# A change to a kernel

A Trainium2 kernel in raw Bass. Each change is traced through the code before it is run; then its result is given, and at the end why.

## The inputs

From the reference program:

~~~python
D_MODEL = 1024
BATCH = 1
SEQ = 256
DEPTH = 1
GRID_W = 64
CTX_LEN = 256
N_MOD = 6
NORM_EPS = 1e-6
MIX_WIDTH = D_MODEL
RET_HEADS = 4
RET_WIDTH = MIX_WIDTH // 2
RET_DV = RET_WIDTH // RET_HEADS
RET_DK = RET_DV // 2
RET_CHUNK = 128
DIFF_HEADS = 4
DIFF_WIDTH = MIX_WIDTH - RET_WIDTH
DIFF_DV = DIFF_WIDTH // DIFF_HEADS
DIFF_D = DIFF_DV // 2
Q_BLOCK = 128
ROPE_DIM = RET_DK
ROPE_BASE = 10000.0
RET_QK_COLS = RET_HEADS * RET_DK
IN_SPLITS = (RET_QK_COLS, 2 * RET_QK_COLS, 2 * RET_QK_COLS + RET_WIDTH, 2 * RET_QK_COLS + 2 * RET_WIDTH, 2 * RET_QK_COLS + 2 * RET_WIDTH + DIFF_WIDTH, 2 * RET_QK_COLS + 2 * RET_WIDTH + 2 * DIFF_WIDTH)
IN_COLS = 2 * RET_QK_COLS + 2 * RET_WIDTH + 3 * DIFF_WIDTH
PEER_HEADS = 8
PEER_NKEYS = 128
PEER_N_EXPERTS = PEER_NKEYS * PEER_NKEYS
PEER_QDIM = 256
PEER_HALF = PEER_QDIM // 2
PEER_TOPK = 16
PEER_BLOCK = 128
D_PLE = 256
D_MIX = 2 * D_MODEL
GM_WIDTH = D_MIX // 2
GM_HEADS = 8
GM_HEAD_DIM = GM_WIDTH // GM_HEADS
def setup_inputs(seed=0):
    out = dict(first_inputs(seed))
    for name, value in second_inputs(seed + 1).items():
        if name != "x":
            out[name + "_2"] = value
    return out
def setup_inputs(seed=0):
    import zlib
    import numpy as np
    out = dict(_drawn_inputs(seed))
    spreads = {}
    factors = {'norm1_g': 8.0,
     'norm2_g': 8.0,
     'ret_norm_g': 8.0,
     'diff_qk_norm_g': 8.0,
     'diff_lambda': 5.666,
     'diff_norm_g': 31.422,
     'peer_w_query': 3.233,
     'peer_sub_keys': 3.243,
     'peer_u': 3.617,
     'peer_v': 3.233,
     'gm_ln_g_2': 91.11,
     'gm_ln_b_2': 200.0,
     'conv_b_2': 29.878,
     'ple_norm_2': 200.0,
     'ple_b_gate_2': 200.0,
     'ffn1_norm_2': 8.0,
     'mix_norm_2': 4.573,
     'gm_b_s_2': 28.2,
     'gm_out_norm_2': 8.0,
     'dt_bias_2': 3.046,
     'a_log_2': 4.511,
     'd_skip_2': 52.971,
     'ssm_norm_2': 8.0,
     'ffn2_norm_2': 8.0,
     'p_2': 2.884,
     'ple_w_gate_2': 4.152,
     'ple_w_proj_2': 2.893}
    for name, (base, spread) in spreads.items():
        noise = np.random.default_rng([zlib.crc32(name.encode()), seed]).standard_normal(out[name].shape)
        drawn = base * np.exp(spread * noise) if base else spread * noise
        out[name] = __import__('jax').numpy.asarray(drawn.astype(out[name].dtype))
    for name, factor in factors.items():
        out[name] = (out[name] * factor).astype(out[name].dtype)
    return out
~~~

## The kernel

This version passes the check below. Parts that the changes do not touch are left out, as marked.

~~~python
from contextlib import ExitStack
import numpy as np
import concourse.bass as bass
from concourse import mybir
F32 = mybir.dt.float32
F32R = mybir.dt.float32r
BF16 = mybir.dt.bfloat16
U32 = mybir.dt.uint32
ALU = mybir.AluOpType
ACT = mybir.ActivationFunctionType
AXX = mybir.AxisListType.X
MUL, ADD, SUB, MAX, MIN, EQ = ALU.mult, ALU.add, ALU.subtract, ALU.max, ALU.min, ALU.is_equal
# ... lines 13 to 17 left out
HF = CH // 2
NH = 4
AHEAD = 3
# ... lines 21 to 29 left out
def offsets(spec):
    at, out = 0, {}
# ... lines 32 to 36 left out
ROFF, NROW = offsets(ROWS)
# ... lines 38 to 41 left out
    def wait_ge(self, sem, value):
        if self.passed.get(sem.name, 0) < value:
            self.passed[sem.name] = value
            self.e.wait_ge(sem, value)
# ... lines 46 to 48 left out
    def did(self, ins, sem=None):
        sem = self.own if sem is None else sem
        self.given[sem.name] = self.given.get(sem.name, 0) + 1
        self.prev = (sem, self.given[sem.name])
        return ins.then_inc(sem, 1)
def bc(ap, axis, n):
    a = ap.unsqueeze(axis)
# ... lines 56 to 63 stand in the diff
    j = h - (2 * NU - NG)
    return range(16 * j // NG, 16 * (j + 1) // NG) if j >= 0 else range(0)
PEER_U, PEER_V = {}, {}
def peer_order():
    order = [("u", c) for c in range(NU)]
# ... lines 69 to 72 left out
    return order
for _n, (_k, _c) in enumerate(peer_order()):
    (PEER_U if _k == "u" else PEER_V)[_c] = U_PEER + 2 * _n
def ffn_at(base, c):
# ... lines 77 to 168 stand in the diff
    while n < min(split + AHEAD + (u in ORD), len(SPLIT)):
        needed = range(u, 2 * (SPLIT[n] // 2 - NRAW) + 2)
        if any(w < U_OUT1 and HALVES[w][0] == "mod" for w in needed):
# ... lines 172 to 174 left out
REACH = [reach(u) if u <= U_OUT1 else min(ORD[u] + AHEAD + 1, len(SPLIT)) for u in range(U_END)]
def win_tables():
    evac, n = {}, 0
# ... lines 178 to 188 left out
    return max([WIN_EVAC[q, j] for q in range(p) for j in tiles_of(GROUPS[q]) if win_bank(q, j) == bank], default=0)
# ... lines 190 to 196 stand in the diff
def turned_at(j, i, k):
    return 16 * j + 8 * i + k + 1
# ... lines 199 to 205 stand in the diff
            return es.enter_context(nc.sbuf_tensor(name, [128, *shape], dt))
        def sem(name):
            return es.enter_context(nc.semaphore(name))
        PB = [es.enter_context(nc.psum_tensor(f"pb{i}", [128, 512], F32)) for i in range(8)]
# ... lines 210 to 212 left out
        HX = sb("HX", 2, 8, 256, dt=F32R)
        HC = sb("HC", 2, 8, 256, dt=F32R)
        cols = sb("cols", NCOL)
        rows = sb("rows", NROW)
        x = sb("x", 2, 1024)
        x_keep = nc.dram_tensor("x_keep", (128, 2048), F32).ap()
        modT = sb("modT", 48, 2)
        sm = sb("sm", 64)
        fsc = sb("fsc", 3, 256)
        AW = 26000
        ar = sb("ar", AW)
        def col(name):
            return cols[:, COFF[name][0]:COFF[name][1]]
# ... lines 226 to 228 left out
        class Arena:
            def __init__(self, at=0):
                self.at = at
            def get(self, *shape, dt=None):
                n = 1
                for s in shape:
                    n *= s
                v = ar[:, self.at:self.at + n]
                self.at += n
                assert self.at <= AW, self.at
                if dt is not None:
                    v = v.bitcast(dt)
                if len(shape) == 2:
                    v = v.rearrange("p (a b) -> p a b", a=shape[0])
                if len(shape) == 3:
                    v = v.rearrange("p (a b c) -> p a b c", a=shape[0], b=shape[1])
                return v
        s_v, s_a, s_p = sem("s_v"), sem("s_a"), sem("s_p")
        s_rows, s_cols, s_x, s_dist = sem("s_rows"), sem("s_cols"), sem("s_x"), sem("s_dist")
        s_big, s_gw, s_pt, s_out = sem("s_big"), sem("s_gw"), sem("s_pt"), sem("s_out")
        s_raw = [sem(f"s_raw{i}") for i in range(NRAW)]
        s_hi, s_lov, s_lop, s_used, s_keys = (sem("s_hi"), sem("s_lov"), sem("s_lop"), sem("s_used"),
                                              sem("s_keys"))
        s_std = sem("s_std")
        s_tr, s_f, s_fh, s_fl = sem("s_tr"), sem("s_f"), sem("s_fh"), sem("s_fl")
        s_nd, s_nt, s_nf, s_nh, s_nl, s_eps = (sem("s_nd"), sem("s_nt"), sem("s_nf"), sem("s_nh"), sem("s_nl"),
                                               sem("s_eps"))
        s_t0 = sem("s_t0")
# ... lines 257 to 262 stand in the diff
            sem("s_win"), sem("s_wev"), sem("s_sqk"), sem("s_qn"), sem("s_qs"), sem("s_qk"), sem("s_rk"), sem("s_ht"),
# ... lines 264 to 290 left out
        def landed(u):
            n = u // 2
            return s_raw[n % NRAW], 16 * (n // NRAW + 1)
# ... lines 294 to 297 left out
        def used(u):
            return ORD[u] + 1
        def read(u):
# ... lines 301 to 307 stand in the diff
            pair = (w_hi[:, ORD[u] % NH, :], w_lo[:, ORD[u] % NH, :])
            return pair if pat is None else [p.rearrange(pat, **kw) for p in pair]
        a1 = Arena()
        ctx = a1.get(2, 1024)
# ... lines 312 to 314 left out
        msk = a1.get(4, 1024)
        kTd = a1.get(4, 512)
        PT = a1.get(2, 1024)
        yv = a1.get(2, 1024)
        dist = a1.get(4, 512)
# ... lines 320 to 327 left out
        crow_ctx, scr, junk = msk[:, 0, :], msk[:, 1, :], msk[:, 2, :]
# ... lines 329 to 336 left out
        rs = sm[:, 58:62]
        epsc = sm[:, 56:57]
        part, root_ = sb_[:, 0:2], sb_[:, 2:4]
# ... lines 340 to 346 stand in the diff
        s1, s2 = yv[:, 0, 0:512], yv[:, 1, 0:512]
        r8 = sa[:, 0:8]
        sqk = [PT[:, 0, 0:512], PT[:, 0, 512:1024]]
        dg4 = PT[:, 1, 0:512].rearrange("p (i t) -> p i t", i=4)
# ... lines 351 to 471 left out
        def hl(k, i):
            return [HX[:, s_, k, i * 128:(i + 1) * 128] for s_ in range(2)]
        def cl(k, i):
            return [cat[k // 8][:, s_, k % 8, i * 128:(i + 1) * 128] for s_ in range(2)]
# ... lines 476 to 486 stand in the diff
            k = n - TB_U
            H_ = cat[k // 8]
            return H_[:, 0, k % 8, :], H_[:, 1, k % 8, :], col("catg")[:, k:k + 1], None
# ... lines 490 to 501 left out
        def bank_of(n):
            for first, banks in ((TB_Y, (4, 5, 6, 7)), (TB_U, (4, 5, 6, 7)), (TB_RET, (4, 5)),
                                 (TB_DIFF, (6, 7))):
                if n >= first:
# ... lines 506 to 523 stand in the diff
                    e.dma_start(skeep, keys_d).then_inc(s_keys, 16)
                if n == U_QUERY // 2 + 4:
                    e.wait_ge(s_res, result(N_PEER, 1, 1))
                    e.dma_start(x_keep, x[:, :, :].rearrange("p i d -> p (i d)")).then_inc(s_xkeep, 16)
# ... lines 528 to 533 stand in the diff
                e.dma_start(raw[:, n % NRAW, :], wall[n]).then_inc(s_raw[n % NRAW], 16)
            for i in range(2):
                for hf in range(2):
                    s_ = slice(hf * 512, (hf + 1) * 512)
                    e.wait_ge(s_fin, 2 * i + hf + 1)
                    e.dma_start(out_d[i * 128:(i + 1) * 128, s_], gt[:, i, s_]).then_inc(s_out, 16)
            e.wait_ge(s_out, 64)
        def tensor_program(e):
            t = Engine(e, s_used)
            def mm(o, l, r, start, stop):
                return e.matmul(o, l, r, start=start, stop=stop, skip_group_check=True)
# ... lines 545 to 548 left out
            def block(n, src, nt=2):
                b, old = bank_of(n)
                if old is not None:
                    t.wait_ge(s_fl, old + 1)
                for i in range(nt):
                    ins = e.transpose(PB[b][:, i * 128:(i + 1) * 128], src(i), ident)
                t.did(ins, s_tr)
            def mod_block(n):
                u = HALF_OF["mod", n]
# ... lines 558 to 583 stand in the diff
                    i0 = (i % 2) * 128
                    for kk in range(2):
                        k = 2 * hh + kk
                        ins = mm3(o, [src[:, s_, k, i0:i0 + 128] for s_ in range(2)], [v_[:, kk, c0:512] for v_ in wv],
# ... lines 588 to 592 left out
            def head_turn(bank, srcs):
                for j, s_ in enumerate(srcs):
                    ins = e.transpose(PB[bank][:, j * 128:(j + 1) * 128], s_, ident)
                t.did(ins, s_ht)
            for name, n, *more in FRONT:
# ... lines 598 to 616 stand in the diff
# ... lines 617 to 698 left out
            def turn_rows(j, i):
                t.wait_ge(s_res, result(j, i, 1))
                t.wait_ge(s_nd, 4 + 2 * j + i + 1)
# ... lines 702 to 725 left out
            def row_of(first, ones, dg, banks):
                for k in range(8):
                    yield
                    t.wait_ge(s_dg, first + k + 1)
                    t.did(mm(PB[banks[k // 4]][:, (k % 4) * 128:(k % 4 + 1) * 128], ones, dg[:, k % 2, :], True, True),
                          s_row)
            def row1():
                t.wait_ge(s_ones, 1)
                t.wait_ge(s_fl, TB_RET)
# ... lines 735 to 970 left out
            def y_blocks():
                t.wait_ge(s_yn, 4)
                t.wait_ge(s_fl, TB_Y)
# ... lines 974 to 989 left out
        def scalar_program(e):
            a = Engine(e, s_a)
            made = 0
            def act(out, in_, func, scale=1.0, bias=None, acc=None, sig=None, free=False):
                if not free:
                    a.settle()
                kw = {} if bias is None else {"bias": bias}
# ... lines 997 to 1005 stand in the diff
                        a.wait_ge(s_used, made - NH + 1)
                    act(w_hi[:, made % NH, :], raw_half(w), ACT.Copy, sig=s_hi)
                    made += 1
            def high(n):
                hi, _, gain, shift = block_of(n)
                if shift is None:
# ... lines 1012 to 1018 stand in the diff
                act(t1, t1, ACT.Exp, scale=-1.0, sig=s_spa)
                a.wait_ge(s_sp, 2 * n + 2)
                act(t3, t2, ACT.Ln, sig=s_spa)
            def halves_squared(j, i, scr_):
                for hf in range(2):
                    a.wait_ge(s_res, result(j, i, hf))
                    act(scr_, x[:, i, hf * 512:(hf + 1) * 512], ACT.Square, scale=1.0 / 32,
                        acc=rs[:, 2 * i + hf:2 * i + hf + 1])
# ... lines 1027 to 1032 left out
            def highs(j, i, ks=range(8)):
                for k in ks:
                    if j == N_PEER:
                        if k % 2:
# ... lines 1037 to 1039 left out
                            act(scaled4[:, k % 4, :], norm_bank(j, i, k), ACT.Identity, scale=G2[:, k:k + 1],
                                bias=modT[:, 24 + k, 0:1])
# ... lines 1042 to 1065 left out
            a.wait_ge(s_cols, 16)
            act(c2, c2, ACT.Silu, sig=s_c2)
# ... lines 1068 to 1078 stand in the diff
                if name == "gammas":
# ... lines 1080 to 1092 stand in the diff
                    for i in tiles_of(g):
# ... lines 1094 to 1098 left out
                        src = PB[2][:, 256 * (i == 2):256 + 256 * (i == 2)] if narrow else PB[i][:, :]
# ... lines 1100 to 1136 left out
                elif name == "mask":
                    lf, lb = lg[:, n:n + 1], lg[:, 4 + n:5 + n]
                    a.wait_ge(s_dist, 16)
                    a.wait_ge(s_mk, 2 * n + 1)
                    act(msk[:, n, 0:512], mtmp[0], ACT.Exp)
                    act(msk[:, n, 512:1024], dist[:, 2, :], ACT.Exp, scale=lf)
                    if n:
                        a.wait_ge(s_mk, 2 * n)
# ... lines 1145 to 1170 left out
            for c in range(8):
                for m in range(2):
                    ahead(U_QUERY + 2 * c + m)
                a.wait_ge(s_used, used(U_QUERY + 2 * c + 1))
# ... lines 1175 to 1227 left out
            def ffn(base, n0):
                def gate_up(c):
# ... lines 1230 to 1232 left out
                    a.wait_ge(s_used, used(at[0] + 1))
# ... lines 1234 to 1303 left out
            for gi, (dst, f) in enumerate([(m_v, ACT.Gelu), (m_v, ACT.Gelu), (m_u, ACT.Gelu), (m_u, ACT.Gelu),
# ... lines 1305 to 1310 left out
                a.wait_ge(s_used, used(U_IN2 + 4 * gi + 3))
# ... lines 1312 to 1351 left out
        def vector_program(e):
            v = Engine(e, s_v)
            made = 0
            def tt(out, a_, b_, op, sig=None, free=False):
                if not free:
                    v.settle()
                v.did(e.tensor_tensor(out, a_, b_, op), sig)
            def ts(out, a_, c0, c1=None, op0=MUL, op1=None, sig=None):
                v.settle()
                if op1 is None:
                    v.did(e.tensor_scalar(out, a_, c0, None, op0), sig)
                else:
                    v.did(e.tensor_scalar(out, a_, c0, c1, op0, op1), sig)
            def stt(out, a_, s_, b_, op0=MUL, op1=ADD, sig=None, free=False):
                if not free:
                    v.settle()
                v.did(e.scalar_tensor_tensor(out, a_, s_, b_, op0, op1), sig)
# ... lines 1369 to 1374 left out
            def rcp(out, a_, sig=None):
                v.settle()
                v.did(e.reciprocal(out, a_), sig)
            def ahead(u):
                nonlocal made
                while made < REACH[u]:
                    w = SPLIT[made]
                    if w not in LO_POOL:
                        v.wait_ge(s_hi, made + 1)
                        tt(w_lo[:, made % NH, :], raw_half(w), w_hi[:, made % NH, :].bitcast(F32), SUB, sig=s_lov)
                    made += 1
# ... lines 1386 to 1392 stand in the diff
                hi, lo, gain, shift = block_of(n)
                if shift is None:
                    stt(lo, block_bank(n), gain, hi.bitcast(F32), MUL, SUB, sig=s_fl, free=True)
                else:
                    tt(lo, fsc[:, n % 3, :], hi.bitcast(F32), SUB, sig=s_fl, free=True)
            def blocks(first, n):
                for k in range(n):
                    scaled(first + k)
                    if k:
                        low(first + k - 1)
                    yield
                low(first + n - 1)
            def turn(first, n):
                for _ in blocks(first, n):
                    pass
            def softplus(n, out, a_, t1, t2, t3, sign):
# ... lines 1409 to 1416 left out
                tt(t2, t2, out, ADD)
                rcp(t2, t2)
                tt(t3, t3, t2, MUL)
                tt(t3, t3, t1, MUL)
# ... lines 1421 to 1427 stand in the diff
                def difference(k):
# ... lines 1429 to 1444 left out
            def norm(j, last, add):
# ... lines 1446 to 1457 left out
                else:
# ... lines 1459 to 1461 left out
                    norm_lows(j, 0, range(4, 8))
# ... lines 1463 to 1480 stand in the diff
                red(r_, heads8(sqk[n % 2]))
                ts(r_, r_, 1.0 / 64, EPS, MUL, ADD, sig=s_qn)
# ... lines 1483 to 1491 left out
            def rope(ap, i, sig):
# ... lines 1493 to 1512 left out
            def maxima(n):
                i, h, r = n // 4, n % 4, n % 2
                for p in range(2):
# ... lines 1516 to 1518 left out
                    ts(m_, m_, qneg[:, i, 2 * h + p:2 * h + p + 1], sig=s_mx)
            def mean_squares(ysq, i, c0, at):
                y_ = yv[:, i, c0:c0 + 512]
# ... lines 1522 to 1537 stand in the diff
                    softplus(0, lg, row("logit"), sa[:, 0:8], sb_[:, 0:8], sc[:, 0:8], -1)
                    ts(lg, lg, -1.0, sig=s_lg)
# ... lines 1540 to 1544 left out
                    tt(lam, sa[:, 0:1], sa[:, 1:2], SUB)
# ... lines 1546 to 1563 stand in the diff
                    v.wait_ge(s_wev, group_done(3 if n < 2 else 4))
                    unit(n, pj(n, 1536, 2048) if n < 2 else pj(n - 2, 2048, 2560))
                elif name == "rope":
                    if n < 2:
                        rope(pj(n, 1536, 2048), n, s_qk)
                    elif n < 4:
                        rope(pj(n - 2, 2048, 2560), n - 2, s_qk)
                    else:
# ... lines 1572 to 1578 stand in the diff
                    maxima(n)
                elif name == "turn" and n == 7:
                    combine(7)
                elif name == "mask":
                    lf, lb = lg[:, n:n + 1], lg[:, 4 + n:5 + n]
                    v.wait_ge(s_dist, 16)
                    ts(mtmp[0], dist[:, 1, :], lb)
                    stt(mtmp[0], dist[:, 0, :], lf, mtmp[0], sig=s_mk)
                    v.wait_ge(s_mka, n + 1)
# ... lines 1588 to 1621 left out
            def row_of(first, colap, dst, dg, banks):
                for k in range(8):
                    if k >= 2 or first:
                        v.wait_ge(s_row, first + max(k - 1, 0))
                    ts(dg[:, k % 2, :], ident, colap(k), sig=s_dg)
                    yield
                v.wait_ge(s_row, first + 8)
# ... lines 1629 to 1638 left out
            steps = row_of(0, lambda k: modT[:, 16 + k, 0:1], gate, dg1, [6, 7])
            for k in range(1, 4):
# ... lines 1641 to 1650 stand in the diff
                    c_ = slice(8 * half_, 8 * half_ + 8)
                    v.settle()
                    for vals, idx, src in jobs:
# ... lines 1654 to 1786 left out
            def ffn(base, n0):
                def gate_up(c):
# ... lines 1789 to 1793 left out
                    v.wait_ge(s_used, used(at[1] + 1))
# ... lines 1795 to 1817 left out
            for c in range(6):
                for m in range(2):
                    ahead(U_XBC + 2 * c + m)
                v.wait_ge(s_used, used(U_XBC + 2 * c + 1))
# ... lines 1822 to 1948 left out
            for i in range(2):
                for g_ in range(2):
                    s_ = slice(g_ * 512, (g_ + 1) * 512)
# ... lines 1952 to 1958 left out
            def added(i):
# ... lines 1960 to 1968 left out
            def gates(i):
                for hf in range(2):
                    s_ = slice(hf * 512, (hf + 1) * 512)
                    tt(gt[:, i, s_], PB[GT_BANK[2 * i + hf]][:, :], big2[:, s_], ADD, sig=s_gt, free=True)
            def gated_rows(i):
                for hf in range(2):
                    s_ = slice(hf * 512, (hf + 1) * 512)
                    v.wait_ge(s_sg2, 2 * i + hf + 1)
# ... lines 1977 to 1983 stand in the diff
                    stt(gt[:, i, s_], x[:, i, s_], root_[:, i:i + 1], big2[:, 1024 + hf * 512:1536 + hf * 512], MUL, MUL,
                        sig=s_fin)
            v.wait_ge(s_t0, N_END + 1)
            gates(0)
            gated_rows(0)
            v.wait_ge(s_used, used(U_PLEG + 7))
# ... lines 1990 to 1993 left out
        def gpsimd_program(e):
            p = Engine(e, s_p)
            made = 0
            def ahead(u):
                nonlocal made
                while made < REACH[u]:
                    w = SPLIT[made]
                    if w in LO_POOL:
                        if w in (U_PEER + 7, U_PEER + 20):
                            p.wait_ge(*LOW[w - 1])
                        p.wait_ge(s_hi, made + 1)
                        p.settle()
                        p.did(e.tensor_tensor(w_lo[:, made % NH, :], raw_half(w),
                                              w_hi[:, made % NH, :].bitcast(F32), SUB), s_lop)
                    made += 1
# ... lines 2009 to 2016 left out
            e.dma_start(big[:, 0:2048], bigrows_d[0:2048].partition_broadcast(128)).then_inc(s_big, 16)
            e.dma_start(gw, gws_d.rearrange("p (h t) -> p h t", h=8)).then_inc(s_gw, 16)
# ... lines 2019 to 2025 left out
            e.dma_start(big2, bigrows_d[2048:4096].partition_broadcast(128)).then_inc(s_big, 16)
            e.dma_start(pT, pT_d.rearrange("p (k t) -> p k t", k=2)).then_inc(s_pt, 16)
# ... lines 2028 to 2043 left out
def kernel(**inputs):
# ... lines 2045 to 2058 left out
    wr = a["w_mod"][0].T.reshape(48, 128, HF)
# ... lines 2060 to 2075 left out
    wall = np.concatenate(chunks)
# ... lines 2077 to 2079 left out
    quarter = 16
# ... lines 2081 to 2107 left out
    dist = np.stack([np.maximum(d, 0), np.maximum(-d, 0), d + 256, 256 - d]).astype(f)
    dist = dist.reshape(4, 2, 128, 256).transpose(2, 0, 1, 3).reshape(128, 2048)
    pT = a["p_2"][0, 0].T.reshape(2, 128, 256).transpose(1, 0, 2).reshape(128, 512)
# ... lines 2111 to 2117 stand in the diff
    aps = [nc.dram_tensor(f"in_{k}", v.shape, F32, kind="ExternalInput").ap() for k, v in arrays.items()]
    out = nc.dram_tensor("out", (256, 1024), F32, kind="ExternalOutput").ap()
    program(nc, *aps, out, wall.shape[0])
    res = run(nc, [{f"in_{k}": v for k, v in arrays.items()}], core_ids=[0])
    return res.results[0]["out"].reshape(1, 256, 1024)
~~~

## The check

Each version is built for the chip and then run in the instruction-level simulator with its race detector on. The run must end, and the outputs must be finite and agree with the reference within bounds. A version can fail by a data race, a semaphore race, a deadlock, NaN or inf, wrong values, a read of memory that it has not written, or a refusal by the build. The simulator fills memory that was never written with NaN and refuses most reads of bytes that still belong to an earlier tile.

## Change 1, to the kernel above

~~~diff
--- before.py
+++ after.py
@@ -56,8 +56,8 @@
     shape = list(a.shape)
     shape[axis] = n
     return a.broadcast_to(shape)
-U_FRONT, U_OUT1, U_QUERY, U_PEER = 0, 72, 80, 96
-U_FFN1, U_XBC, U_IN2, U_OUT2, U_FFN2, U_PLEP, U_PLEG, U_END = 352, 418, 430, 454, 470, 536, 538, 546
+U_FRONT, U_OUT1, U_QUERY, U_PEER = 0, 40, 48, 64
+U_FFN1, U_XBC, U_IN2, U_OUT2, U_FFN2, U_PLEP, U_PLEG, U_END = 320, 386, 398, 422, 438, 504, 506, 514
 NU = 26
 NG = 22
 def blocks_after(h):
@@ -77,92 +77,108 @@
     gate = base if c == 0 else base + 4 + 6 * (c - 1)
     down = base + 8 + 6 * c if c < 10 else base + 64
     return gate, gate + 2, down
-LO_POOL = (set(range(84, 96 + 5)) | set(range(96 + 7, 96 + 12))
-           | set(range(96 + 20, 96 + 25))
-           | set(range(421, 457)))
+LO_POOL = (set(range(U_QUERY, U_PEER + 5)) | set(range(U_PEER + 7, U_PEER + 12))
+           | set(range(U_PEER + 20, U_PEER + 25))
+           | set(range(U_XBC + 3, U_OUT2 + 3)))
 GROUPS = [3, 4, 5, 0, 1, 2]
 def tiles_of(g):
     return [0, 1] if g in (2, 3) else [0, 1, 2, 3]
-MOD_PE = range(6)
-EARLY = [6, 0, 7, 1, 8, 9, 2, 10, 3, 11, 12, 4, 13, 5, 14, 15]
+MOD_PE = [8, 9, 10, 11, 12, 14]
+NMOD = 16
 def front_steps():
     steps = []
-    def mods(a, b):
-        steps.extend(("mod", n) for n in range(a, b))
+    def mods(*ns):
+        steps.extend(("mod", n) for n in ns)
     def win(p, h, *more):
         steps.append(("win", p, h))
         steps.extend(more)
-    for n in EARLY[:8]:
-        mods(n, n + 1)
-    steps.append(("diag", 0))
-    for n in EARLY[8:]:
-        mods(n, n + 1)
-    steps.extend([("xturn", 0), ("gain", 0)])
-    win(0, 0, ("cturn", 0))
-    win(0, 1, ("cturn", 1), ("cturn", 2), ("ctx", 0), ("ctx", 1))
-    win(0, 2, ("cturn", 3), ("ctx", 2), ("ctx", 3))
-    win(0, 3, ("evac", 0), ("ctx", 4), ("ctx", 5))
-    win(1, 0, ("ctx", 6), ("ctx", 7), ("square", 0))
-    mods(16, 18)
-    win(1, 1, ("square", 1), ("unit", 0))
-    mods(18, 19)
-    win(1, 2, ("rope", 0), ("unit", 1), ("gammas", 0))
-    mods(19, 20)
-    win(1, 3, ("evac", 1), ("rope", 1))
-    mods(20, 22)
+    mods(0, 8, 1, 9)
+    steps.extend([("diag", 0), ("xturn", 0)])
+    mods(2)
+    steps.extend([("diag", 1), ("cturn", 0), ("gain", 0), ("rows", 0)])
+    mods(10, 3, 11)
+    steps.extend([("xturn", 1), ("cturn", 1), ("gain", 1), ("rows", 1)])
+    win(0, 0)
+    mods(4, 12, 5, 13)
+    steps.extend([("xturn", 2), ("cturn", 2), ("gain", 2), ("rows", 2)])
+    win(0, 1)
+    mods(6, 14, 7, 15)
+    steps.extend([("xturn", 3), ("cturn", 3), ("gain", 3), ("rows", 3)])
+    win(0, 2)
+    win(0, 3, ("evac", 0))
+    mods(16, 17)
+    win(1, 0, ("square", 0), ("square", 1), ("unit", 0))
+    mods(18)
+    win(1, 1, ("rope", 0), ("unit", 1))
+    mods(19)
+    win(1, 2, ("rope", 1))
+    mods(20, 21)
+    win(1, 3, ("evac", 1), ("gammas", 0))
     win(2, 0, ("square", 2), ("square", 3), ("unit", 2), ("qturn", 0), ("qturn", 1))
-    mods(22, 23)
+    mods(22)
     win(2, 1, ("rope", 2), ("unit", 3), ("qturn", 2), ("qturn", 3))
-    mods(23, 24)
+    mods(23)
     win(2, 2, ("rope", 3), ("square", 4), ("unit", 4))
+    mods(24)
     win(2, 3, ("evac", 2), ("square", 5), ("unit", 5))
+    mods(25)
     win(3, 0, ("kturn", 0), ("kturn", 1))
-    mods(24, 26)
+    mods(26, 27)
     win(3, 1, ("kturn", 2), ("kturn", 3), ("score", 0))
-    mods(26, 27)
+    mods(28)
     win(3, 2, ("score", 1), ("turn", 0))
-    mods(27, 28)
+    mods(29)
     steps.extend([("score", 2), ("weigh", 0), ("turn", 1)])
     win(3, 3, ("evac", 3), ("score", 3), ("weigh", 1), ("turn", 2))
-    mods(28, 30)
+    mods(30, 31)
     steps.extend([("score", 4), ("weigh", 2), ("turn", 3)])
-    win(4, 0, ("score", 5), ("weigh", 3), ("turn", 4), ("mask", 0))
-    mods(30, 31)
+    win(4, 0, ("score", 5), ("weigh", 3), ("turn", 4))
+    mods(32, 33)
     win(4, 1, ("score", 6), ("weigh", 4), ("turn", 5), ("rope", 4))
-    mods(31, 32)
+    mods(34, 35)
     win(4, 2, ("score", 7), ("weigh", 5), ("turn", 6), ("rope", 5))
-    mods(32, 33)
-    win(4, 3, ("evac", 4), ("weigh", 6), ("turn", 7), ("mask", 1))
-    mods(33, 34)
-    win(5, 0, ("rturn", 0), ("weigh", 7), ("mask", 2))
-    win(5, 1, ("rturn", 1), ("mask", 3))
-    mods(34, 36)
-    win(5, 2, ("rscore", 0), ("dnorm", 0))
-    mods(36, 38)
+    mods(36, 37)
+    win(4, 3, ("evac", 4), ("weigh", 6), ("turn", 7))
+    mods(38, 39)
+    win(5, 0, ("rturn", 0), ("weigh", 7), ("mask", 0), ("mask", 1))
+    win(5, 1, ("rturn", 1), ("mask", 2))
+    win(5, 2, ("rscore", 0), ("mask", 3), ("dnorm", 0))
     win(5, 3, ("evac", 5), ("rscore", 1), ("rweigh", 0))
-    mods(38, 40)
-    steps.extend([("added", 1), ("rscore", 2), ("rweigh", 1)])
-    mods(40, 42)
-    steps.extend([("rscore", 3), ("rweigh", 2)])
-    mods(42, 43)
-    steps.extend([("rweigh", 3), ("dblocks", 0)])
-    mods(43, 48)
-    steps.extend([("rnorm", 0), ("added", 2)])
+    steps.extend([("rscore", 2), ("rweigh", 1), ("added", 1)])
+    steps.extend([("rscore", 3), ("rweigh", 2), ("rweigh", 3), ("dblocks", 0), ("rnorm", 0)])
     return steps
 FRONT = front_steps()
-def front_halves():
-    order = [s for s in FRONT if s[0] in ("mod", "win")]
-    first = [s for s in order if s[:2] == ("win", 0)]
-    rest = [s for s in order if s not in first]
-    at = rest.index(("mod", EARLY[12]))
-    return rest[:at] + first + rest[at:]
-HALVES = front_halves()
+HALVES = [s for s in FRONT if s[0] == "win" or (s[0] == "mod" and s[1] < NMOD)]
 assert len(HALVES) == U_OUT1
 HALF_OF = {s: u for u, s in enumerate(HALVES)}
 SPLIT = [u for u in range(U_END) if u >= U_OUT1 or HALVES[u][0] == "win"]
 ORD = {u: n for n, u in enumerate(SPLIT)}
-LO_POOL |= {HALF_OF["win", p, h] for p in (0, 3, 4, 5) for h in range(4)} | set(range(U_QUERY, U_QUERY + 4))
-MOD_V = [s[1] for s in HALVES if s[0] == "mod" and s[1] not in MOD_PE]
+LO_POOL |= {HALF_OF["win", p, h] for p in (0, 3, 4, 5) for h in range(4)}
+GATE2 = range(40, 48)
+MOD_V = [s[1] for s in FRONT if s[0] == "mod" and s[1] not in MOD_PE] + list(GATE2)
+def mod_slot(n):
+    return (n % 4, (n - NMOD) // 4) if n < GATE2[0] else (4 + n % 2, (n - GATE2[0]) // 2)
+def mod_issue():
+    at, u = {}, 0
+    for s in FRONT:
+        if s in HALF_OF:
+            u = HALF_OF[s]
+        elif s[0] == "mod" or s[0] == "mask":
+            at[s] = u
+    for n in GATE2:
+        at["mod", n] = U_OUT1 + (n - GATE2[0]) // 2
+    out, chunk = {}, 0
+    for n in range(NMOD, 48):
+        if n < NMOD + 4:
+            before = HALF_OF["win", 0, 2]
+        elif n in GATE2[:2]:
+            before = at["mask", 3]
+        else:
+            before = at["mod", n - (2 if n in GATE2 else 4)]
+        chunk = max(chunk, (before + 9) // 2)
+        out.setdefault(chunk, []).append(n)
+    return out
+MOD_ISSUE = mod_issue()
 def reach(u):
     split = sum(1 for w in SPLIT if w < u)
     n = split
@@ -190,7 +206,7 @@
 def group_done(g):
     p = GROUPS.index(g)
     return max(WIN_EVAC[p, i] for i in tiles_of(g))
-TB_X, TB_CTX, TB_DIFF, TB_RET, TB_U, TB_Y = 0, 8, 16, 20, 24, 32
+TB_DIFF, TB_RET, TB_U, TB_Y = 16, 20, 24, 32
 N_PEER, N_F1, N_MIX, N_F2, N_PLE, N_END = range(6)
 def result(j, i, half):
     return 4 * j + 2 * i + half + 1
@@ -199,7 +215,7 @@
 def bank_turned(j, i, k):
     return turned_at(j, i, k if i else 7 if j == N_PEER else k // 4 * 4 + 3)
 CTX_AT = {0: -256, 1: 256 - 512, 4: 768 - 2048, 5: 1280 - 2560}
-def program(nc, wall, keys_d, cols_d, rows_d, bigrows_d, crow_d, dist_d, x_d, ctx_d, pT_d, gws_d, out_d, n_chunks):
+def program(nc, wall, keys_d, cols_d, rows_d, bigrows_d, crow_d, wmod_d, dist_d, x_d, ctx_d, pT_d, gws_d, out_d, n_chunks):
     assert n_chunks * 2 == U_END
     with ExitStack() as es:
         def sb(name, *shape, dt=F32):
@@ -257,6 +273,7 @@
         s_xkeep, s_xback = sem("s_xkeep"), sem("s_xback")
         s_res = sem("s_res")
         s_sp, s_spa, s_lg, s_lam, s_lama = sem("s_sp"), sem("s_spa"), sem("s_lg"), sem("s_lam"), sem("s_lama")
+        s_rawm = [sem(f"s_rawm{i}") for i in range(6)]
         s_crow, s_c2, s_modu, s_modv, s_mod = sem("s_crow"), sem("s_c2"), sem("s_modu"), sem("s_modv"), sem("s_mod")
         s_mk, s_mka = sem("s_mk"), sem("s_mka")
         s_win, s_wev, s_sqk, s_qn, s_qs, s_qk, s_rk, s_ht, s_heads = (
@@ -301,7 +318,9 @@
             if u in ORD:
                 return LOW[u]
             n = HALVES[u][1]
-            return (s_modu, MOD_PE.index(n) + 1) if n in MOD_PE else (s_modv, MOD_V.index(n) + 1)
+            return (s_modu, MOD_PE.index(n) + 1) if n in MOD_PE else summed(n)
+        def summed(n):
+            return s_modv, MOD_V.index(n) + 1
         def raw_half(u):
             return raw[:, (u // 2) % NRAW, (u % 2) * HF:(u % 2 + 1) * HF]
         def parts(u, pat=None, **kw):
@@ -340,7 +359,8 @@
         dgn = fsc[:, 2, :].rearrange("p (i t) -> p i t", i=2)
         c2 = col("c2")
         c2v = c2.rearrange("p (k j) -> p k j", j=2)
-        pm = PB[3][:, 0:96].rearrange("p (n j) -> p n j", j=2)
+        pm = [PB[6 + b][:, 0:12].rearrange("p (n j) -> p n j", j=2) for b in range(2)]
+        mod_raw = [msk[:, h, :] for h in range(4)] + [dist[:, 2 * h:2 * h + 2, :].rearrange("p a b -> p (a b)") for h in range(2)]
         G1 = sc[:, 0:16].rearrange("p (k j) -> p k j", j=2)
         G2 = sa[:, 0:8]
         qkg = row("qkg")
@@ -476,11 +496,10 @@
         def y_block(i, k):
             return yv[:, i, k * 128:(k + 1) * 128]
         def block_of(n):
-            if n < TB_CTX:
-                return HX[:, 0, n, :], HX[:, 1, n, :], G1[:, n, 0:1], modT[:, n, 0:1]
             if n < TB_DIFF:
-                k = n - TB_CTX
-                return HC[:, 0, k, :], HC[:, 1, k, :], G1[:, k, 1:2], modT[:, k, 1:2]
+                k, j = n // 4 * 2 + n % 2, n % 4 // 2
+                H_ = HC if j else HX
+                return H_[:, 0, k, :], H_[:, 1, k, :], G1[:, k, j:j + 1], modT[:, k, j:j + 1]
             if n < TB_U:
                 k = n - TB_RET if n >= TB_RET else 4 + n - TB_DIFF
                 return HC[:, 0, k, :], HC[:, 1, k, :], mg[:, k:k + 1], None
@@ -506,18 +525,20 @@
                     return banks[(n - first) % len(banks)], n - len(banks) if n - first >= len(banks) else None
         def block_bank(n):
             if n < TB_DIFF:
-                return PB[4 + n % 8 // 2][:, n % 2 * 256:n % 2 * 256 + 256]
+                return PB[4 + n % 4 // 2][:, n % 2 * 256:n % 2 * 256 + 256]
             return PB[bank_of(n)[0]][:, 0:256]
         def sync_program(e):
             e.dma_start(cols[:, :], cols_d).then_inc(s_cols, 16)
             e.dma_start(crow_ctx, crow_d[1024:2048].partition_broadcast(128)).then_inc(s_crow, 16)
             e.dma_start(crow, crow_d[0:1024].partition_broadcast(128)).then_inc(s_crow, 16)
             for n in range(n_chunks):
+                if n == 1:
+                    e.dma_start(x[:, :, :], x_d.rearrange("(i p) d -> p i d", p=128)).then_inc(s_x, 16)
                 if n == 2:
+                    e.dma_start(ctx, ctx_d.rearrange("(i p) d -> p i d", p=128)).then_inc(s_x, 16)
+                if n == 6:
                     e.dma_start(rows[:, :], rows_d.partition_broadcast(128)).then_inc(s_rows, 16)
-                    e.dma_start(x[:, :, :], x_d.rearrange("(i p) d -> p i d", p=128)).then_inc(s_x, 16)
-                    e.dma_start(ctx, ctx_d.rearrange("(i p) d -> p i d", p=128)).then_inc(s_x, 16)
-                if n == 14:
+                if n == 10:
                     e.dma_start(dist, dist_d.rearrange("p (a b) -> p a b", a=4)).then_inc(s_dist, 16)
                 if n == U_QUERY // 2:
                     e.wait_ge(s_pt_, 8)
@@ -528,6 +549,17 @@
                 if n == PEER_V[44] // 2:
                     e.wait_ge(s_w, 24)
                     e.dma_start(x[:, :, :].rearrange("p i d -> p (i d)"), x_keep).then_inc(s_xback, 16)
+                for m in MOD_ISSUE.get(n, []):
+                    place, times = mod_slot(m)
+                    if m < NMOD + 4:
+                        e.wait_ge(*summed(15))
+                        e.wait_ge(s_std, 2)
+                    elif m in GATE2[:2]:
+                        e.wait_ge(s_mk, 8)
+                        e.wait_ge(s_mka, 4)
+                    else:
+                        e.wait_ge(*summed(m - (2 if m in GATE2 else 4)))
+                    e.dma_start(mod_raw[place], wmod_d[m - NMOD]).then_inc(s_rawm[place], 16)
                 if n >= NRAW:
                     for u in (2 * (n - NRAW), 2 * (n - NRAW) + 1):
                         e.wait_ge(*read(u))
@@ -558,26 +590,28 @@
                 w = raw_half(u).rearrange("p (k n) -> p k n", k=8)
                 t.wait_ge(*landed(u))
                 t.wait_ge(s_c2, 1)
+                quarter, q = n % 8 // 2, MOD_PE.index(n)
+                if quarter >= 2:
+                    t.wait_ge(s_mod, quarter - 1)
                 for k in range(8):
-                    ins = mm(pm[:, n, :], w[:, k, :], c2v[:, k, :], k == 0, k == 7)
+                    ins = mm(pm[quarter % 2][:, q, :], w[:, k, :], c2v[:, k, :], k == 0, k == 7)
                 t.did(ins, s_modu)
-            def first_turn(n, src, dg):
-                for i in range(2):
-                    ins = mm(block_bank(n)[:, i * 128:(i + 1) * 128], src[:, i, n % 8 * 128:(n % 8 + 1) * 128],
-                             dg4[:, dg + i, :], True, True)
-                t.did(ins, s_tr)
+            def first_turn(h, src, j):
+                for k in (2 * h, 2 * h + 1):
+                    for i in range(2):
+                        ins = mm(block_bank(4 * h + 2 * j + k % 2)[:, i * 128:(i + 1) * 128], src[:, i, k * 128:(k + 1) * 128],
+                                 dg4[:, 2 * j + i, :], True, True)
+                    t.did(ins, s_tr)
             def projection(p, hh):
                 g, u = GROUPS[p], HALF_OF["win", p, hh]
                 wv = parts(u, "p (k n) -> p k n", k=2)
                 t.wait_ge(*LOW[u])
-                t.wait_ge(s_fl, TB_X + 2 * hh + 2)
+                t.wait_ge(s_fl, 4 * hh + 2)
                 for i in tiles_of(g):
                     if hh == 0 and win_free(p, i):
                         t.wait_ge(s_wev, win_free(p, i))
-                    if hh == 0 and i == 3 and p == 0:
-                        t.wait_ge(s_mod, 1)
                     if i >= 2:
-                        t.wait_ge(s_fl, TB_CTX + 2 * hh + 2)
+                        t.wait_ge(s_fl, 4 * hh + 4)
                     c0 = 256 if (g == 0 and i >= 2) else 0
                     o = PB[win_bank(p, i)][:, 256 * (i == 2):256 + 256 * (i == 2)] if c0 else PB[i][:, :]
                     src = HX if i < 2 else HC
@@ -598,19 +632,21 @@
                 if name == "mod" and n in MOD_PE:
                     mod_block(n)
                 elif name == "xturn":
+                    t.wait_ge(s_x, 16)
+                    t.wait_ge(s_nd, 2)
+                    if n:
+                        t.wait_ge(s_f, 2 * n)
+                    first_turn(n, x, 0)
+                elif name == "cturn":
                     t.wait_ge(s_x, 32)
-                    t.wait_ge(s_nd, 2)
-                    for k in range(8):
-                        first_turn(TB_X + k, x, 0)
-                elif name == "cturn":
                     t.wait_ge(s_nd, 4)
-                    t.wait_ge(s_f, 2 * n + 2)
-                    for k in (2 * n, 2 * n + 1):
-                        first_turn(TB_CTX + k, ctx, 2)
+                    if n:
+                        t.wait_ge(s_fh, 4 * n)
+                    first_turn(n, ctx, 1)
                 elif name == "win":
                     projection(n, more[0])
                 elif name == "qturn":
-                    t.wait_ge(s_f, 16)
+                    t.wait_ge(s_fl, 16)
                     t.wait_ge(s_qk, 2)
                     if n >= 2:
                         t.wait_ge(s_heads, n - 1)
@@ -997,9 +1033,9 @@
                 if acc is not None:
                     kw["accum_out"] = acc
                 a.did(e.activation(out, in_, func, scale=scale, **kw), sig)
-            def ahead(u):
+            def ahead(u, only=False):
                 nonlocal made
-                while made < REACH[u]:
+                while made < (ORD[u] + 1 if only else REACH[u]):
                     w = SPLIT[made]
                     a.wait_ge(*landed(w))
                     if made >= NH:
@@ -1012,7 +1048,13 @@
                     a.wait_ge(s_tr, n + 1)
                     act(hi, block_bank(n), ACT.Copy, scale=gain, sig=s_fh)
                 else:
-                    a.wait_ge(s_f, n + 1)
+                    if n % 4 < 2:
+                        a.wait_ge(s_f, n // 4 * 2 + n % 4 + 1)
+                    else:
+                        a.wait_ge(s_tr, n // 4 * 4 + 4)
+                        if n >= 3:
+                            a.wait_ge(s_fl, n - 2)
+                        act(fsc[:, n % 3, :], block_bank(n), ACT.Identity, scale=gain, bias=shift)
                     act(hi, fsc[:, n % 3, :], ACT.Copy, sig=s_fh)
             def softplus_parts(n, t1, t2, t3):
                 a.wait_ge(s_sp, 2 * n + 1)
@@ -1068,11 +1110,12 @@
             a.wait_ge(s_crow, 32)
             for r in (crow_ctx, crow):
                 act(r, r, ACT.Silu, sig=s_c2)
-            a.wait_ge(s_x, 32)
-            for i, s in enumerate([x[:, 0, :], x[:, 1, :], ctx[:, 0, :], ctx[:, 1, :]]):
-                act(scr, s, ACT.Square, scale=1.0 / 32, acc=rs[:, i:i + 1])
             a.wait_ge(s_eps, 1)
-            act(rs, rs, ACT.Sqrt, bias=epsc, sig=s_std)
+            for j, src in enumerate((x, ctx)):
+                a.wait_ge(s_x, 16 * j + 16)
+                for i in range(2):
+                    act(scr, src[:, i, :], ACT.Square, scale=1.0 / 32, acc=rs[:, 2 * j + i:2 * j + i + 1])
+                act(rs[:, 2 * j:2 * j + 2], rs[:, 2 * j:2 * j + 2], ACT.Sqrt, bias=epsc, sig=s_std)
             def qk_rows(n):
                 return pj(n, 1536, 2048) if n < 2 else pj(n - 2, 2048, 2560)
             for name, n, *more in FRONT:
@@ -1080,13 +1123,12 @@
                     softplus_parts(0, sa[:, 0:8], sb_[:, 0:8], sc[:, 0:8])
                     a.wait_ge(s_lam, 1)
                     act(sa[:, 0:2], sa[:, 0:2], ACT.Exp, sig=s_lama)
-                elif name == "gain":
-                    ahead(HALF_OF["win", 0, 0])
-                    for k in range(8):
-                        high(TB_X + k)
-                elif name == "ctx":
-                    high(TB_CTX + n)
-                elif name == "win" or (name == "mod" and n >= 16):
+                elif name == "rows":
+                    for b in range(4 * n, 4 * n + 4):
+                        high(b)
+                        if b % 4 == 1:
+                            ahead(HALF_OF["win", 0, n], only=True)
+                elif name == "win":
                     ahead(HALF_OF[(name, n, *more)])
                 elif name == "evac":
                     g, u = GROUPS[n], HALF_OF["win", n, 3]
@@ -1386,7 +1428,7 @@
             def scaled(n):
                 _, _, gain, shift = block_of(n)
                 if shift is not None:
-                    v.wait_ge(s_tr, n // 2 * 2 + 2)
+                    v.wait_ge(s_tr, n // 4 * 4 + 2)
                     ts(fsc[:, n % 3, :], block_bank(n), gain, shift, MUL, ADD, sig=s_f)
             def low(n):
                 v.wait_ge(s_fh, n + 1)
@@ -1421,7 +1463,7 @@
                 ts(t1, a_, float(sign), 0.0, MUL, MAX)
                 tt(out, t1, t3, ADD)
             def inverse(j, i):
-                v.wait_ge(s_std, 1 + 2 * j + i + 1)
+                v.wait_ge(s_std, 2 + 2 * j + i + 1)
                 rcp(root_[:, i:i + 1], root_[:, i:i + 1])
                 ts(dgn[:, i, :], ident, root_[:, i:i + 1], sig=s_nd)
             def norm_lows(j, i, ks):
@@ -1463,18 +1505,30 @@
                     inverse(j, 1)
                 norm_lows(j, 1, range(8))
             def mod_block(n):
-                u = HALF_OF["mod", n]
-                w = raw_half(u)
-                v.wait_ge(*landed(u))
-                if n < 16:
+                if n >= NMOD:
+                    place, times = mod_slot(n)
+                    w = mod_raw[place]
+                    v.wait_ge(s_rawm[place], 16 * times + 16)
+                else:
+                    u = HALF_OF["mod", n]
+                    w = raw_half(u)
+                    v.wait_ge(*landed(u))
                     v.wait_ge(s_c2, 2)
                     v.did(e.scalar_tensor_tensor(junk, w, 1.0, crow_ctx, MUL, MUL, accum_out=modT[:, n, 1:2]))
                     v.wait_ge(s_c2, 3)
                 v.settle()
                 v.did(e.scalar_tensor_tensor(w, w, 1.0, crow, MUL, MUL, accum_out=modT[:, n, 0:1]), s_modv)
-            def added_mods(a_, b, n):
-                bias = col("bmod")[:, a_:b]
-                tt(modT[:, a_:b, 0:n], modT[:, a_:b, 0:n], bc(bias, 2, n), ADD)
+            def added_mods(a_, b):
+                tt(modT[:, a_:b, 0], modT[:, a_:b, 0], col("bmod")[:, a_:b], ADD)
+            def gains(h):
+                for n in (2 * h, 2 * h + 1, 2 * h + 8, 2 * h + 9):
+                    src = modT[:, n, :]
+                    if n in MOD_PE:
+                        v.wait_ge(s_modu, MOD_PE.index(n) + 1)
+                        src = pm[h % 2][:, MOD_PE.index(n), :]
+                    ts(modT[:, n, :], src, col("bmod")[:, n:n + 1], op0=ADD, sig=s_mod if n == 2 * h + 9 else None)
+                s_ = slice(2 * h, 2 * h + 2)
+                stt(G1[:, s_, :], modT[:, 2 * h + 8:2 * h + 10, :], 1.0, bc(col("n1")[:, s_], 2, 2), ADD, MUL)
             def unit(n, ap):
                 r_ = r8s[:, n, :]
                 v.wait_ge(s_sqk, n + 1)
@@ -1522,16 +1576,13 @@
                 tt(ysq[:, i, :], y_, y_, MUL)
                 red(r16[:, at:at + 4], heads4(ysq[:, i, :]))
             v.wait_ge(s_cols, 16)
-            ctx_blocks = blocks(TB_CTX, 8)
             for name, n, *more in FRONT:
                 if name == "mod" and n not in MOD_PE:
-                    if n >= 16:
-                        ahead(HALF_OF[name, n])
                     mod_block(n)
                 elif name == "diag":
-                    v.wait_ge(s_std, 1)
-                    rcp(rs, rs)
-                    for i in range(4):
+                    v.wait_ge(s_std, n + 1)
+                    rcp(rs[:, 2 * n:2 * n + 2], rs[:, 2 * n:2 * n + 2])
+                    for i in (2 * n, 2 * n + 1):
                         ts(dg4[:, i, :], ident, rs[:, i:i + 1], sig=s_nd)
                 elif name == "gammas":
                     v.wait_ge(s_rows, 16)
@@ -1546,18 +1597,12 @@
                     ts(lam, lam, LAM_INIT, op0=ADD)
                     ts(mg[:, 4:8], mg[:, 4:8], 1.0 - LAM_INIT)
                 elif name == "gain":
-                    ahead(HALF_OF["win", 0, 0])
-                    added_mods(len(MOD_PE), 16, 2)
-                    v.wait_ge(s_modu, len(MOD_PE))
-                    tt(modT[:, 0:6, :], pm[:, 0:6, :], bc(col("bmod")[:, 0:6], 2, 2), ADD, sig=s_mod)
-                    for j in range(2):
-                        ts(G1[:, :, j], modT[:, 8:16, j], 1.0, op0=ADD)
-                        tt(G1[:, :, j], G1[:, :, j], col("n1"), MUL)
-                    turn(TB_X, 8)
-                elif name == "ctx":
-                    next(ctx_blocks)
-                    if n == 7:
-                        next(ctx_blocks, None)
+                    gains(n)
+                elif name == "rows":
+                    scaled(4 * n)
+                    scaled(4 * n + 1)
+                    for b in range(4 * n, 4 * n + 4):
+                        low(b)
                 elif name == "win":
                     ahead(HALF_OF[(name, n, *more)])
                 elif name == "unit":
@@ -1572,7 +1617,7 @@
                         v.wait_ge(s_wev, group_done(0))
                         rope(pj(n - 4, 0, 512), n - 4, s_rk)
                 elif name == "added":
-                    added_mods(*((16, 40) if n == 1 else (40, 48)), 1)
+                    added_mods(NMOD, GATE2[0])
                 elif name == "score":
                     if n:
                         combine(n - 1)
@@ -1641,10 +1686,15 @@
                 ahead(U_OUT1 + k)
                 for _ in range(2):
                     next(steps, None)
+                mod_block(GATE2[2 * k - 2])
+                mod_block(GATE2[2 * k - 1])
             turn(TB_RET, 4)
             ahead(U_OUT1 + 4)
             for _ in steps:
                 pass
+            mod_block(GATE2[6])
+            mod_block(GATE2[7])
+            added_mods(GATE2[0], 48)
             norm(N_PEER, U_OUT1 + 7, lambda i: gated(i, gate, yo1))
             def top16(jobs):
                 for half_ in range(2):
@@ -1977,7 +2027,7 @@
                     tt(gt[:, i, s_], gt[:, i, s_], prs[:, s_] if i else PB[4 + hf][:, :], MUL, free=True)
                     tt(x[:, i, s_], x[:, i, s_], gt[:, i, s_], ADD, sig=s_res)
             def scaled_rows(i):
-                v.wait_ge(s_std, 1 + 2 * N_END + i + 1)
+                v.wait_ge(s_std, 2 + 2 * N_END + i + 1)
                 rcp(root_[:, i:i + 1], root_[:, i:i + 1])
                 for hf in range(2):
                     s_ = slice(hf * 512, (hf + 1) * 512)
@@ -2111,7 +2161,7 @@
     gws = a["gm_w_s_2"][0].transpose(2, 0, 1).reshape(128, 1024)
     keys = a["peer_sub_keys"][0].transpose(3, 0, 1, 2).reshape(128, CH)
     arrays = {"wall": wall, "keys": keys, "cols": cols_h, "rows": rows_h, "bigrows": big_h, "crow": np.concatenate([a["c"][0], a["c_ctx"]]),
-              "dist": dist,
+              "wmod": wr[NMOD:], "dist": dist,
               "x": a["x"][0], "ctx": a["ctx"][0], "pT": pT, "gws": gws}
     arrays = {k: np.ascontiguousarray(v) for k, v in arrays.items()}
     nc = bacc.Bacc("TRN2", target_bir_lowering=False, num_devices=1)
~~~

### Trace

1. Hunks in order.
- Offsets: U_OUT1 becomes 40 and U_END 514. LO_POOL is written relative to them.
- FRONT is reordered. HALVES keeps 16 mods and 24 wins. `mod_slot` and `mod_issue` are new.
- TB_X and TB_CTX go. `wmod_d` and six `s_rawm` semaphores arrive.
- `read`/`summed` change. `pm` moves from PB[3] to PB[6]/PB[7]. `mod_raw` lies over msk and dist.
- `block_of` and `block_bank` interleave x and ctx by quarters in PB[4]/PB[5].
- Sync: x loads at chunk 1, ctx at 2, rows at 6, dist at 10. Mod loads are inserted.
- PE: per-quarter mods and turns.
- ACT: `only`, per-source statistics, ctx blocks scaled on ACT.
- Vector: `gains`, `diag` in two parts, late GATE2 mods. Host: `wmod`.

2. Offsets. 16+24=40 agrees with the assert. Every later start drops by 32. Old 84..100 together with 80..83 equals U_QUERY..U_PEER+4, and 421..456 equals the old U_XBC+3..U_OUT2+2. The LO_POOL set is unchanged.

3. HALVES by number: mods 0,8,1,9,2,10,3,11 are u=0..7, win(0,0) is 8, mods 4,12,5,13 are 9..12, win(0,1) is 13, mods 6,14,7,15 are 14..17, win(0,2) is 18, win(0,3) is 19. MOD_V begins 0,1,2,3,4,5,13,6,7,15, so `summed(15)` is s_modv 10, matching the vector order.

4. Does a mod load on sync deadlock? Mods 16..19 have before=18, chunk 13. Mod 15 lies in chunk 8, and the splits of ahead(13) reach at most u=20, chunk 10. Mod 20 has before=19, chunk 14; mod 16 follows ahead(19), which reaches u=22, chunk 11. Mods 40 and 41 have before=38, chunk 23; mask 3 needs at most half 41, chunk 20. Mod 42 is chunk 24, and mod 40 follows ahead(41), up to half 44, chunk 22. Mod 46 is chunk 25, and mod 44 follows ahead(43), half 46, chunk 23. All of these are ahead of the blocked chunk.

5. Overwriting msk and dist. The first loads wait `summed(15)` and `s_std, 2`, which cover crow_ctx, junk and scr. Mask n is written by ACT after s_mk 2n+1, which the vector engine gives after mod 39. GATE2 loads wait s_mk 8 and s_mka 4, so the printed dist reads are finished. The place of `crow` is left out, so whether it survives until mod 47 cannot be judged.

6. Block rotation. s_tr counts 4h+2j+k%2 in issue order. xturn 1 waits s_f 2 before PB[4] is rewritten; cturn 1 waits s_fh 4 before PB[5]. ACT block 3 takes fsc slot 0 after s_fl 1; block 6 takes slot 0 after s_fl 4; block 7 takes slot 1 after s_fl 5. Vector block 4 takes slot 1 after low(0..3). G1 and modT reach ACT through s_f, since `scaled` comes after `gains`. These are ordered.

7. Projection: hh=0 waits s_fl 2 for x and 4 for ctx; hh=3 waits 14 and 16. The lows run 0..15 in that order. `if hh == 0 and i == 3` protected pm in PB[3], and pm has left that bank.

8. Statistics. Before, everything waited `s_x, 32`, the full total of both loads. Now sync issues
`if n == 1: e.dma_start(x[:, :, :], ...).then_inc(s_x, 16)`
`if n == 2: e.dma_start(ctx, ...).then_inc(s_x, 16)`
with nothing between them that waits for x. ACT waits `a.wait_ge(s_x, 16 * j + 16)`, so 16 for j=0, and PE waits `t.wait_ge(s_x, 16)` in xturn. Does 16 mean that x has landed?

9. Both DMAs go from the same queue. The Trainium skill's DMA page states that a DMA's 16 increments come from engines that finish independently, that completion is not FIFO per issuing engine, and that two DMAs in flight on one semaphore can meet a wait of 16 with a mixture, stale partitions having been observed. Example: 15 engines finish x and one of them also finishes ctx; s_x reads 16 while the last engine's share of x is missing. ACT then squares x partitions that are not there.

10. Could something else order ctx after x? Sync's waits before n=2 are on cols/crow nowhere; chunk reads are waited for only from `n >= NRAW`, with NRAW's value left out, and those concern raw slots, not x. MOD_ISSUE starts at chunk 13. The wait at 16 therefore can be met by different increments. The other rings take care here: `s_raw` and `s_rawm` have a semaphore per slot, and s_crow is waited at its full 32.

11. pm banks. `gains(0)` waits s_modu 1, then reads `pm[0][:, 0, :]` in PB[6]. PE's mod 9 writes column q=1 of the same bank. Is mod 9 ordered before that read? The vector engine has waited for landed chunks and for s_std, not for s_modu 2, which comes only before n=9. Nothing orders the two, and the Trainium skill's PSUM page makes different columns of one bank and quadrant a collision. The same holds at h=1: mod 10 needs s_modu 3 while mod 11 may be writing PB[7]. In time, PE very probably finished the small mod 9 earlier, as vector has mod 1, mod 2 and both diags to pass. This is a second, later fault.

12. The reuse side of pm: mod 12 writes PB[6] after s_mod 1, and mod 14 writes PB[7] after s_mod 2; each s_mod comes with the last bias add of its quarter. This direction is ordered.

13. Shifted s_std counts: two signals before the norms now, so `2 + 2 * j + i + 1` fits. `qturn` waits s_fl 16, all blocks. Operands of `gains` are [128,2,2] against the broadcast n1, legal on the vector engine.

14. Weighing. The deadlock traces close, and so do the rotations of fsc and PB[4]/PB[5]. Two places stay open: the partial wait on s_x, met first and present on every schedule as an ambiguous wait, and the pm bank overlap, met after it. The forecast is a semaphore race on s_x at value 16. Remaining doubt lies in whether the detector separates increments of two DMAs from one queue.

Verdict before the run: it fails with a semaphore race (chance of passing: 22 in 100).

### Result

The version failed with a semaphore race.

~~~text
SemaphoreRace: Activation (I-14779) waits for semaphore $105 s_x >= 16, which can be met by SP (I-56) (incremented it to 16) and also by SP (I-58) (incremented it to 32): on hardware the wait may pass after either.
~~~

## Trying a fix

Steps 8 to 10 found it: I-56 is the x load, I-58 the ctx load, I-14779 ACT's wait at 16. Sync must wait for x before issuing ctx; this keeps every `s_x` count. Step 11's pm overlap is closed too, by waiting for the quarter's last PE mod.

~~~diff
--- before.py
+++ after.py
@@ -536,4 +536,5 @@
                     e.dma_start(x[:, :, :], x_d.rearrange("(i p) d -> p i d", p=128)).then_inc(s_x, 16)
                 if n == 2:
+                    e.wait_ge(s_x, 16)
                     e.dma_start(ctx, ctx_d.rearrange("(i p) d -> p i d", p=128)).then_inc(s_x, 16)
                 if n == 6:
@@ -1525,5 +1526,5 @@
                     src = modT[:, n, :]
                     if n in MOD_PE:
-                        v.wait_ge(s_modu, MOD_PE.index(n) + 1)
+                        v.wait_ge(s_modu, min(2 * h + 2, h + 3))
                         src = pm[h % 2][:, MOD_PE.index(n), :]
                     ts(modT[:, n, :], src, col("bmod")[:, n:n + 1], op0=ADD, sig=s_mod if n == 2 * h + 9 else None)
~~~

The ctx increments now follow all sixteen of x, so 16 has one meaning and 32 stays the total. Sync waits only on its own earlier load, so no cycle arises. The `s_modu` counts become 2, 4, 5 and 6; PE gives each before it needs that quarter's `s_mod`. The remaining risk is another fault in the reordered front, hidden by this early stop, perhaps where the arena lines are left out. Chance of passing: 66 in 100.

The patched version passed the check.

The pass confirms that issuing `ctx` behind `e.wait_ge(s_x, 16)` cures the race on `s_x`; the patched version was not run on a chip. It adds more order than needed: `ctx` and every later load on sync now wait for `x`, an overlap given up. A semaphore per load, as `s_raw` has per slot, would keep it. No run tested the `s_modu` hunk alone, so it is not proven.

## Why change 1 failed

The rule that decides the case comes from the message and from the Trainium skill's page "DMA: Bandwidth & Descriptors". The engines of one DMA finish independently, so two DMAs in flight on one semaphore can fill a partial count with a mixture. Before the change the readers of both loads waited for the full total of 32, which no mixture reaches early. On a chip the scalar engine could square partitions of `x` that have not landed; not run.

The trace in hindsight. The forecast before the run was right. Steps 8 to 10 decided it, and they hold. The result settles the doubt in step 14: the checker does separate two DMAs of one queue.

The second fault, step 11, is not shown by any run. The patched version closes it by the code: `gains` now waits for the highest `s_modu` count of the quarter (2, 4, 5 and 6 for `h` = 0 to 3) before it reads `pm`. Step 5 left the place of `crow` open because its lines are left out, and step 10 left the value of `NRAW` open.

To carry over. When a change splits a wait for the full total of two DMAs into a wait for the first one alone, check that each DMA has its own semaphore or that the second is issued only after the first has landed. Being issued in order on one queue does not make the partial count safe.
